# A change to a kernel

A Trainium2 kernel in raw Bass. Each change is traced through the code before it is run; then its result is given, and at the end why.

## The inputs

From the reference program:

~~~python
D_MODEL = 1024
BATCH = 1
SEQ = 512
DEPTH = 1
DEC_BATCH = 8
DEC_SEQ = 4
PAST_LEN = 256
PAGE_SIZE = 128
GDN_HEADS = 8
GDN_HEAD_DIM = 64
GDN_WIDTH = GDN_HEADS * GDN_HEAD_DIM
CONV_WIDTH = 4
CONV_DIM = 3 * GDN_WIDTH
GDN_CHUNK = 64
FOX_HEADS = 8
FOX_HEAD_DIM = 64
FOX_WIDTH = FOX_HEADS * FOX_HEAD_DIM
Q_BLOCK = 128
N_EXPERTS = 64
N_GROUPS = 8
TOPK_GROUPS = 4
TOP_K = 8
EXPERT_FF = 256
SHARED_FF = 256
ROUTED_SCALE = 2.5
DEEPNORM_ALPHA = (2.0 * DEPTH) ** 0.25
DEEPNORM_BETA = (8.0 * DEPTH) ** -0.25
LN_EPS = 1e-5
RMS_EPS = 1e-6
IN_SIZES = (CONV_DIM, GDN_WIDTH, GDN_HEADS, GDN_HEADS, FOX_WIDTH, FOX_WIDTH, FOX_WIDTH, FOX_HEADS, D_MODEL, D_MODEL)
N_IN = sum(IN_SIZES)
kernel_name = 'hybrid_gdn_fox_moe_deepnorm_adaln_step'
~~~

The reference program's inputs, by name, type and shape:

~~~text
x_prompt: float32 [1, 512, 1024]
x_sample: float32 [8, 4, 1024]
c_prompt: float32 [1, 1024]
c_sample: float32 [8, 1024]
cache_k: float32 [1, 20, 128, 8, 64]
cache_v: float32 [1, 20, 128, 8, 64]
cache_logf: float32 [1, 20, 128, 8]
state_ssm: float32 [1, 8, 8, 64, 64]
state_conv: float32 [1, 8, 3, 1536]
page_table: int32 [8, 2]
w_ada: float32 [1, 1024, 6144]
b_ada: float32 [1, 6144]
w_in: float32 [1, 1024, 5656]
conv_w: float32 [1, 4, 1536]
gdn_a_log: float32 [1, 8]
gdn_dt_bias: float32 [1, 8]
gdn_norm_g: float32 [1, 64]
fox_f_bias: float32 [1, 8]
w_branch_a: float32 [1, 512, 1024]
w_branch_b: float32 [1, 512, 1024]
w_out: float32 [1, 1024, 1024]
ln1_g: float32 [1, 1024]
ln1_b: float32 [1, 1024]
w_router: float32 [1, 1024, 64]
router_bias: float32 [1, 64]
w_gate: float32 [1, 64, 1024, 256]
w_up: float32 [1, 64, 1024, 256]
w_down: float32 [1, 64, 256, 1024]
ws_gate: float32 [1, 1024, 256]
ws_up: float32 [1, 1024, 256]
ws_down: float32 [1, 256, 1024]
ln2_g: float32 [1, 1024]
ln2_b: float32 [1, 1024]
~~~

## The kernel

This version passes the check below. Parts that the changes do not touch are left out, as marked.

~~~python
import numpy as np
import concourse.bass as bass
from concourse import mybir
F32 = mybir.dt.float32
I32 = mybir.dt.int32
U32 = mybir.dt.uint32
ALU = mybir.AluOpType
ACT = mybir.ActivationFunctionType
AX = mybir.AxisListType
P = 128
D = 1024
KD = D // P
SEQ = 512
DB, DS = 8, 4
NS_TOK = DB * DS
PT = SEQ // P
NT = PT + 1
TOK = SEQ + NS_TOK
HALF = TOK // 2
TOKS = [P] * PT + [NS_TOK]
H, HD = 8, 64
W = H * HD
CW = W // P
# ... lines 24 to 27 left out
ALPHA = 2.0 ** 0.25
# ... lines 29 to 32 left out
QUAD = 32
# ... lines 34 to 74 left out
class Tick:
# ... lines 76 to 79 left out
    def inc(self, ins, by=1):
        ins.then_inc(self.sem, by)
        self.n += by
        return self.n
def chained(eng, tick):
    def run(ins):
        eng.wait_ge(tick.sem, tick.inc(ins))
    return run
def build(nc, A, O):
    Tick.live.clear()
    sb = nc.alloc_sbuf_tensor("arena", [P, 53200], F32)
    bank = [nc.alloc_psum_tensor(f"bank{i}", [P, 512], F32) for i in range(8)]
# ... lines 92 to 107 left out
    def done(tick, ins):
        nc.vector.wait_ge(tick.sem, tick.inc(ins))
# ... lines 110 to 113 left out
    hT = at(X0 + 5120, KD, TOK)
# ... lines 115 to 123 left out
    ident, causneg, cumU, ones = const(P), const(P), const(P), const(P)
# ... lines 125 to 150 left out
    MOD_ORDER = (0, 2, 1, 3)
# ... lines 152 to 164 left out
    def send_until(sp, n):
        while sent[0] < min(n, len(stream)):
            i = sent[0]
            src, cols = stream[i]
# ... lines 169 to 183 left out
    vch, ach, gch = Tick(nc, "vector_step"), Tick(nc, "scalar_step"), Tick(nc, "pool_step")
    stored = Tick(nc, "outputs_stored")
    kept += [*loaded, *later_in, *proj_in, vch, ach, gch, stored]
# ... lines 187 to 196 left out
    def mod_product(pe, i, out):
        w = arrived(pe, i)
        for k in range(KD):
            q = slice(QUAD * (k % 4), QUAD * (k % 4) + QUAD)
            mm = nc.tensor.matmul(out[q, :], cT[:, k, :], w[:, k, :], start=k < 4, stop=k >= 4)
        return mm
    with nc.Block() as block:
        @block.gpsimd
        def _(pool):
# ... lines 206 to 212 left out
            fill(ident, (1.0, 0.0), (eq, 0, 1, [[-1, P]]))
            const_done.inc(pool.memset(ones, 1.0))
            fill(sel9, (0.0, 1.0), *((ne, -QUAD * j, 1, [[-1, DB + 1]]) for j in range(4)))
            fill(selP, (0.0, 1.0), *((ne, -QUAD * j, 1, [[0, P]]) for j in range(4)))
            fill(selS.rearrange("p (b t) -> p b t", b=DB), (0.0, 1.0), *((ne, -QUAD * j - 1, 1, [[-1, DB], [0, DS]]) for j in range(4)))
# ... lines 218 to 246 left out
        def _(act):
# ... lines 248 to 253 left out
            for t in range(NT):
                n = TOKS[t]
                for half in range(2):
                    act.wait_ge(xT_mm.sem, 2 * t + half + 1)
                    src = bank[4 + (2 * t + half) % 4][:, 0:4 * n].rearrange("p (k n) -> p k n", k=4)
                    xT_sb.inc(nc.scalar.copy(hT[:, 4 * half:4 * half + 4, t * P:t * P + n], src))
# ... lines 260 to 267 left out
        def _(pe):
            pe.wait_ge(cload.sem, 32)
            pe.wait_ge(const_done.sem, 1)
            for k in range(KD):
                mm = nc.tensor.transpose(bank[4][:, k * 9:k * 9 + 9], call[:, k * P:(k + 1) * P], ident[0:DB + 1, 0:DB + 1])
# ... lines 273 to 277 left out
            def modT_product(i):
                pe.wait_ge(mod_sb.sem, i + 1)
                for k in range(4):
                    cols = slice(512 * MOD_ORDER[i] + P * k, 512 * MOD_ORDER[i] + P * k + P)
                    mm = nc.tensor.matmul(bank[4 + i][:, 9 * k:9 * k + 9], modb[:, cols], sel9, start=True, stop=True)
# ... lines 283 to 285 left out
            for t in range(NT):
                n = TOKS[t]
                for half in range(2):
# ... lines 289 to 291 left out
                    for k in range(4):
                        kk = 4 * half + k
                        mm = nc.tensor.transpose(bank[4 + j % 4][:, k * n:(k + 1) * n], x_tm[0:n, t, kk * P:(kk + 1) * P], ident[0:n, 0:n])
# ... lines 295 to 308 left out
        def _(dve):
            step = chained(dve, vch)
# ... lines 311 to 324 left out
            def modulate(g):
                for kk in range(4 * g, 4 * g + 4):
                    run = hT[:, kk, 0:SEQ]
                    step(nc.vector.tensor_scalar(run, run, modT[:, KD + kk, 0:1], modT[:, kk, 0:1], ALU.mult, ALU.add))
                seqs = hT[:, 4 * g:4 * g + 4, SEQ:TOK].rearrange("p k (b t) -> p k b t", b=DB)
# ... lines 330 to 344 left out
    fq, fk = at(T1, CW, TOK), at(T1 + 2176, CW, TOK)
    k_tm, v_tm = at(T1 + 4352, NT, W), at(T1 + 6912, NT, W)
# ... lines 347 to 349 left out
    fv_mm, fv_sb = Tick(nc, "fox_v_product"), Tick(nc, "fox_v_copied")
    sm_mm, gate_y, gate_l = Tick(nc, "gates_product"), Tick(nc, "gates_y"), Tick(nc, "gates_log")
    lf_done = Tick(nc, "logf_done")
    ktm_mm, ktm_sb = Tick(nc, "k_rows_in_psum"), Tick(nc, "k_rows_copied")
    nF_mm, nF_sb = Tick(nc, "forget_sum"), Tick(nc, "forget_sum_copied")
    lf_load = Tick(nc, "past_logf_loaded")
    def feature_major(w, m, rhs, pair, kt=KD):
        for i in range(2):
            for k in range(kt):
                mm = nc.tensor.matmul(pair[i][:, 0:HALF], w[:, k, m * P:(m + 1) * P],
                                      rhs[:, k, i * HALF:(i + 1) * HALF], start=k == 0, stop=k == kt - 1)
        return mm
    def token_major(out, t, lhs, w, cols, kt=KD):
        n = TOKS[t]
        for k in range(kt):
            mm = nc.tensor.matmul(out, lhs[:, k, t * P:t * P + n], w[:, k, cols], start=k == 0, stop=k == kt - 1)
        return mm
    with nc.Block() as block:
        @block.tensor
        def _(pe):
            w = arrived(pe, 4)
            for m in range(CW):
                mm = feature_major(w, m, hT, bank[2 * m:2 * m + 2])
                fq_mm.inc(mm)
            read_by(4, fq_mm)
            w = arrived(pe, 5)
            for m in range(CW):
                pe.wait_ge(fq_sb.sem, m + 1)
                mm = feature_major(w, m, hT, bank[2 * m:2 * m + 2])
                fk_mm.inc(mm)
            read_by(5, fk_mm)
            w = arrived(pe, 6)
            for t in range(NT):
                pe.wait_ge(fk_sb.sem, t // 2 + 1)
                mm = token_major(bank[t][0:TOKS[t], :], t, hT, w, slice(0, W))
                fv_mm.inc(mm)
            read_by(6, fv_mm)
            pe.wait_ge(small.sem, 96)
            pe.wait_ge(fk_sb.sem, CW)
            for t in range(NT):
                mm = token_major(bank[7][0:TOKS[t], 24 * t:24 * t + 24], t, hT, w24, slice(0, 24))
            sm_mm.inc(mm)
            for t in range(NT):
                pe.wait_ge(fv_sb.sem, t + 1)
                n = TOKS[t]
                for cc in range(CW):
                    mm = nc.tensor.transpose(bank[t][0:n, cc * P:(cc + 1) * P], fk[:, cc, t * P:t * P + n], ident)
# ... lines 397 to 404 left out
        def _(sp):
# ... lines 406 to 412 left out
            sp.wait_ge(fv_sb.sem, NT)
            vp = A["v_prompt"][0, 0].rearrange("(t p) h d -> p t (h d)", p=P)
            stored.inc(sp.dma_start(vp, v_tm[:, 0:PT, :]), 16)
            stored.inc(sp.dma_start(A["v_sample"][0].rearrange("b t h d -> (b t) (h d)"), v_tm[0:NS_TOK, PT, :]), 16)
# ... lines 417 to 420 left out
        def _(act):
            step = chained(act, ach)
            for m in range(CW):
                act.wait_ge(fq_mm.sem, m + 1)
                step(nc.scalar.mul(fq[:, m, 0:HALF], bank[2 * m][:, 0:HALF], SCALE))
                fq_sb.inc(nc.scalar.mul(fq[:, m, HALF:TOK], bank[2 * m + 1][:, 0:HALF], SCALE))
            for t in range(NT):
                act.wait_ge(fv_mm.sem, t + 1)
                fv_sb.inc(nc.scalar.copy(v_tm[0:TOKS[t], t, :], bank[t][0:TOKS[t], :]))
            act.wait_ge(gate_y.sem, 1)
            step(nc.scalar.activation(spt[:, 0], sm, ACT.Abs))
            step(nc.scalar.activation(spt[:, 1], spt[:, 0], ACT.Exp, scale=-1.0))
            step(nc.scalar.activation(nega, nega, ACT.Exp))
            gate_l.inc(nc.scalar.activation(spt[:, 0, :, 0:H], sm[:, :, 0:H], ACT.Exp, scale=-1.0))
            act.wait_ge(gate_y.sem, 2)
            gate_l.inc(nc.scalar.activation(spt[:, 2], spt[:, 1], ACT.Ln))
            act.wait_ge(nF_mm.sem, 1)
            step(nc.scalar.mul(nF[:, 0:SEQ], bank[5][0:H, :], -1.0))
            nF_sb.inc(nc.scalar.mul(nF[:, SEQ:TOK], bank[6][0:H, 0:NS_TOK], -1.0))
        @block.vector
        def _(dve):
            step = chained(dve, vch)
            for m in range(CW):
                dve.wait_ge(fk_mm.sem, m + 1)
                step(nc.vector.tensor_copy(fk[:, m, 0:HALF], bank[2 * m][:, 0:HALF]))
                fk_sb.inc(nc.vector.tensor_copy(fk[:, m, HALF:TOK], bank[2 * m + 1][:, 0:HALF]))
# ... lines 447 to 460 left out
            for t in range(NT):
                dve.wait_ge(ktm_mm.sem, t + 1)
                n = TOKS[t]
# ... lines 464 to 466 left out
    o_rows = at(T2 + 1400, W)
    KV = [at(a, 2 * NPG, W) for a in (T2 + 2000, T2 + 4048, X0 + 13696)]
# ... lines 469 to 475 left out
    PRE = CONV - 1 + SEQ
    NH = DB * (CONV - 1)
    qkv_tm, z_tm = at(0, NT, 3 * W), at(T1 + 4352, NT, W)
    pre = [at(X0 + 9472 + 572 * i, PRE + SAMP) for i in range(2)]
    post, post_s = [at(X0 + 10616, SEQ), at(X0 + 4096, SEQ)], at(7680, CT, NS_TOK)
    hist, histT = at(T2 + 6096, 3 * W, p=NH + CONV), at(T1 + 11520, CT, NH + CONV)
    cnew = at(T1 + 11892, CT, CONV - 1 + NH)
    hist_load, row_zero, conv_sum, conv_act = (Tick(nc, n) for n in ("history_loaded", "rows_zeroed", "conv_summed", "conv_silu"))
    conv_e, conv_th = at(T2 + 6096, TOK), Tick(nc, "conv_tanh")
# ... lines 485 to 504 left out
    def read(group, ins):
        bank_read[group_at[group][0]].inc(ins)
# ... lines 507 to 511 left out
    def projection(pe, m, half, part, ring):
        g = ("in", m, half)
        if part == 0:
# ... lines 515 to 519 left out
        for k in range(4 * part, 4 * part + 4):
            mm = nc.tensor.matmul(out[:, 0:HALF], w[:, k, (m % 4) * P:(m % 4 + 1) * P], hT[:, k, half * HALF:(half + 1) * HALF],
                                  start=k == 0, stop=k == KD - 1)
        if part:
            close_bank(g, mm)
    def gate_z(pe, t, part, ring):
        g, n = ("z", t), TOKS[t]
        if part == 0:
# ... lines 528 to 531 left out
        for k in range(2 * part, 2 * part + 2):
            mm = nc.tensor.matmul(out[0:n, :], hT[:, k, t * P:t * P + n], w[:, k, :], start=k == 0, stop=k == KD - 1)
        if part == 3:
            close_bank(g, mm)
    def conv_rows(pe, m, ring):
        pe.wait_ge(conv_act.sem, m + 1)
        out = open_bank(pe, ("rows", m), ring)
        for t in range(PT):
            mm = nc.tensor.transpose(out[:, t * P:(t + 1) * P], post[m % 2][:, t * P:(t + 1) * P], ident)
        close_bank(("rows", m), mm)
    def sample_rows(pe, i, ring):
        pe.wait_ge(conv_act.sem, 4 * i + 4)
        out = open_bank(pe, ("sample rows", i), ring)
        for j in range(4):
            mm = nc.tensor.transpose(out[0:NS_TOK, j * P:(j + 1) * P], post_s[:, 4 * i + j, :], ident)
        close_bank(("sample rows", i), mm)
    def conv_in(act, m, half):
        run, seqs = windows(pre[m % 2])
        src = filled(act, ("in", m, half))
        if half == 0:
            if m >= 2:
                act.wait_ge(conv_sum.sem, m - 1)
            read(("in", m, 0), nc.scalar.copy(run[:, CONV - 1:CONV - 1 + HALF], src[:, 0:HALF]))
            return
        step = chained(act, ach)
        step(nc.scalar.copy(run[:, CONV - 1 + HALF:PRE], src[:, 0:SEQ - HALF]))
        step(nc.scalar.copy(seqs[:, :, 0:CONV - 1], histT[:, m, 0:NH].rearrange("p (b i) -> p b i", b=DB)))
        read(("in", m, 1), nc.scalar.copy(seqs[:, :, CONV - 1:], src[:, SEQ - HALF:HALF].rearrange("p (b t) -> p b t", b=DB)))
    def conv_silu(act, m):
        act.wait_ge(conv_sum.sem, m + 1)
        ach.inc(nc.scalar.activation(post[m % 2], post[m % 2], ACT.Silu))
        conv_act.inc(nc.scalar.activation(post_s[:, m, :], post_s[:, m, :], ACT.Silu))
    def conv_tanh(act, m):
# ... lines 565 to 567 left out
        ach.inc(nc.scalar.activation(conv_e[:, 0:SEQ], post[m % 2], ACT.Tanh))
        conv_th.inc(nc.scalar.activation(conv_e[:, SEQ:TOK], post_s[:, m, :], ACT.Tanh))
    def conv_gate(dve, m):
        step = chained(dve, vch)
        dve.wait_ge(conv_th.sem, m + 1)
        step(nc.vector.scalar_tensor_tensor(post[m % 2], conv_e[:, 0:SEQ], 1.0, post[m % 2], ALU.add, ALU.mult))
        done(conv_act, nc.vector.scalar_tensor_tensor(post_s[:, m, :], conv_e[:, SEQ:TOK], 1.0, post_s[:, m, :], ALU.add, ALU.mult))
    def conv_part(dve, m, i):
        step = chained(dve, vch)
# ... lines 577 to 579 left out
        if i == 0:
# ... lines 581 to 585 left out
            step(nc.vector.tensor_copy(cnew[:, m, 0:CONV - 1], run[:, SEQ:PRE]))
            step(nc.vector.tensor_copy(cnew[:, m, CONV - 1:].rearrange("p (b i) -> p b i", b=DB), seqs[:, :, DS:]))
            step(nc.vector.tensor_scalar(out, run[:, 0:SEQ], wi, None, ALU.mult))
            step(nc.vector.tensor_scalar(outs, seqs[:, :, 0:DS], wi, None, ALU.mult))
        else:
            step(nc.vector.scalar_tensor_tensor(out, run[:, i:i + SEQ], wi, out, ALU.mult, ALU.add))
            ins = nc.vector.scalar_tensor_tensor(outs, seqs[:, :, i:i + DS], wi, outs, ALU.mult, ALU.add)
            done(conv_sum, ins) if i == CONV - 1 else step(ins)
    def take_rows(dve, m):
        src = filled(dve, ("rows", m))
        read(("rows", m), nc.vector.tensor_copy(qkv_tm[:, 0:PT, m * P:(m + 1) * P], src.ap().rearrange("p (t n) -> p t n", t=PT)))
        was_read(dve, ("rows", m))
# ... lines 598 to 604 left out
    with nc.Block() as block:
        @block.tensor
        def _(pe):
            def scores(j):
# ... lines 609 to 611 left out
                n, r = P * (t + 1), slice(HD * (h % 2), HD * (h % 2) + HD)
# ... lines 613 to 670 left out
        def _(dve):
            step = chained(dve, vch)
            def normalise(t):
# ... lines 674 to 676 left out
                cols = slice(H * t, H * t + H)
# ... lines 678 to 760 left out
    with nc.Block() as block:
# ... lines 762 to 846 left out
        def _(act):
            def take(b):
# ... lines 849 to 851 left out
                for i in range(2):
                    ins = nc.scalar.copy(kT[b % 2][:, 2 * i:2 * i + 2, :], bank[i].ap().rearrange("p (c n) -> p c n", c=2))
# ... lines 854 to 957 left out
    def later_piece(pe, p):
        kind = p[0]
        if kind == "gate":
            _, quarter, m, half, part = p
# ... lines 962 to 993 left out
    def later_out(act, place):
        while fill_rd.n < ends[place]:
# ... lines 996 to 999 left out
            if p[0] == "raw":
                if p[1]:
                    act.wait_ge(fill_mm.sem, GROUP_OF[("rows", p[1] - 1)] + 1)
# ... lines 1003 to 1092 left out
    S = at(T2 + 6656, CW, HD)
# ... lines 1094 to 1110 left out
    with nc.Block() as block:
# ... lines 1112 to 1201 left out
        def _(dve):
# ... lines 1203 to 1206 left out
            def scaled_rows(t, i):
# ... lines 1208 to 1213 left out
                ins = nc.vector.tensor_tensor(hd(out), x, wide(by[:, t, :]), ALU.mult)
# ... lines 1215 to 1227 left out
            for t in range(PT):
# ... lines 1229 to 1235 left out
                for i in range(4):
# ... lines 1237 to 1240 left out
                    ins = nc.vector.tensor_tensor(dec[:, hs, :], pair[:, :, 1, :], dec[:, hs, :], ALU.mult)
# ... lines 1242 to 1273 left out
        def _(act):
            step = chained(act, ach)
            for t in range(PT):
# ... lines 1277 to 1281 left out
                for i in range(4):
                    ins = nc.scalar.copy(trT[:, i], bank[i].ap().rearrange("p (c n) -> p c n", c=CW))
                    tr_sb.inc(ins) if i == 3 else step(ins)
                for h in range(H):
                    act.wait_ge(dec_sub.sem, 2 * t + h // 4 + 1)
                    ins = nc.scalar.activation(dec[:, h, :], bank[h // 4][:, (h % 4) * P:(h % 4 + 1) * P], ACT.Exp, bias=negG[:, t, h:h + 1])
# ... lines 1288 to 1311 left out
        def _(sp):
# ... lines 1313 to 1318 left out
            for half in range(2):
                r = slice(64 * half, 64 * half + 64)
# ... lines 1321 to 1331 left out
            for half in range(2):
                r = slice(64 * half, 64 * half + 64)
# ... lines 1334 to 1336 left out
            for b in range(DB):
                so_back.inc(sp.dma_start(qkv_tm[DS * b:DS * b + DS, PT, 0:W].rearrange("p (h d) -> p h d", h=H),
# ... lines 1339 to 1349 left out
        def _(pool):
# ... lines 1351 to 1355 left out
            for half in range(2):
                r = slice(64 * half, 64 * half + 64)
# ... lines 1358 to 1361 left out
            TT, TS = nc.gpsimd.tensor_tensor, nc.gpsimd.tensor_scalar
            def sum_keys(out):
                n = HD // 2
                while n >= 1:
                    dst = stmp[:, 0:n, :] if n > 1 else out.unsqueeze(1)
                    step(TT(dst, stmp[:, 0:n, :], stmp[:, n:2 * n, :], ALU.add))
                    n //= 2
            for t in range(DS):
                kt, qt = sx[:, t, 1, :], sx[:, t, 0, :]
                step(TT(stmp, sS, over_v(kt), ALU.mult))
                sum_keys(skv)
                step(TS(skv, skv, snab[:, t:t + 1], None, ALU.mult))
                step(TT(skv, skv, sv[:, t, :], ALU.add))
                step(TS(skv, skv, sab[:, t, 0:1], None, ALU.mult))
                step(TT(stmp, over_v(kt), skv.unsqueeze(1).to_broadcast([P, HD, 32]), ALU.mult))
                step(TS(sS, sS, sab[:, t, 1:2], None, ALU.mult))
                step(TT(sS, sS, stmp, ALU.add))
                step(TT(stmp, sS, over_v(qt), ALU.mult))
                sum_keys(so[:, t, :])
            srec.inc(nc.gpsimd.tensor_copy(skv, so[:, 0, :]))
    wo = at(T1 + 6912, KD, 512), at(0, KD, 512)
# ... lines 1383 to 1385 left out
    sqt = at(T2 + 512, W)
    ro = at(T2 + 1600, NT, H)
    on = [at(T2 + 1700 + 512 * i, W) for i in range(2)]
    ro_sum, ro_root, on_done, onT_mm, onT_sb = (Tick(nc, n) for n in (
        "out_squares_summed", "out_norms_rooted", "gated_out_done", "gated_outT_in_psum", "gated_outT_copied"))
    with nc.Block() as block:
        @block.vector
        def _(dve):
            step = chained(dve, vch)
            hd = lambda v: v.rearrange("p (h d) -> p h d", h=H)
            dve.wait_ge(so_back.sem, so_back.n)
            for t in range(NT):
                x = qkv_tm[:, t, 0:W]
# ... lines 1399 to 1403 left out
            for t in range(NT):
# ... lines 1405 to 1407 left out
                step(nc.vector.tensor_tensor(hd(o), hd(qkv_tm[:, t, 0:W]), ro[:, t, :].unsqueeze(2).to_broadcast([P, H, HD]), ALU.mult))
                done(on_done, nc.vector.tensor_tensor(o, o, z_tm[:, t, :], ALU.mult))
        @block.tensor
        def _(pe):
            for t in range(NT):
                n = TOKS[t]
# ... lines 1414 to 1420 left out
                for cc in range(CW):
                    mm = nc.tensor.transpose(bank[t % 2][:, cc * n:(cc + 1) * n], on[t % 2][0:n, cc * P:(cc + 1) * P], ident[0:n, 0:n])
                onT_mm.inc(mm)
        @block.scalar
        def _(act):
            act.wait_ge(ro_sum.sem, 1)
            ro_root.inc(nc.scalar.activation(ro, ro, ACT.Sqrt))
            for t in range(NT):
                n = TOKS[t]
                act.wait_ge(onT_mm.sem, t + 1)
                onT_sb.inc(nc.scalar.copy(oTa[:, :, t * P:t * P + n], bank[t % 2][:, 0:CW * n].rearrange("p (c n) -> p c n", c=CW)))
        @block.sync
        def _(sp):
# ... lines 1434 to 1436 left out
            wo_in[0].inc(sp.dma_start(wo[0], wo_v[:, :, 0:512]), 16)
# ... lines 1438 to 1469 left out
    h2_d = nc.dram_tensor("h2_rows", (TOK, D), F32).ap()
    y_d = nc.dram_tensor("expert_rows", (TOK * TOPK, D), F32).ap()
# ... lines 1472 to 1478 left out
    def load_mod(eng, dst, i, tick):
        cols = slice(D * i, D * i + D)
        tick.inc(eng.dma_start(dst[:, 0, :], mod_d[0:1, cols].broadcast_to([P, D])), 16)
        tick.inc(eng.dma_start(dst[0:NS_TOK, 1, :], mod_d[1:1 + NS_TOK, cols]), 16)
    mT = at(T2, KD, TOK)
    ta, tb = (at(T2 + 4352 + TOK * i, TOK) for i in range(2))
    NG = 2
    sg = [at(T2 + 4352 + 2 * TOK * (1 + i), 2, TOK) for i in range(NG)]
    gate_in = [Tick(nc, f"gate_logits_loaded{i}") for i in range(NG)]
    sg_done, ta_done, tb_done = (Tick(nc, n) for n in ("gates_sigmoid", "branch_a_gated", "branch_b_gated"))
    with nc.Block() as block:
        @block.tensor
        def _(pe):
            pe.wait_ge(branch_in[0].sem, 16)
            for m in range(KD):
                for w, tick, free, rhs, b0 in ((wba, ya_mm, ta_done, oTa, 0), (wbb, yb_mm, tb_done, oTb, 4)):
                    if w is wbb and m < 2:
                        continue
                    b = b0 + 2 * (m % 2)
                    if m >= 2:
                        pe.wait_ge(free.sem, m - 1)
                    tick.inc(feature_major(w, m, rhs, bank[b:b + 2], CW))
        @block.gpsimd
        def _(pool):
            step = chained(pool, gch)
            fl = dict(allow_small_or_imprecise_dtypes=True)
            fill_done.inc(pool.memset(filler, float(FILL)))
            step(pool.memset(at(T2 + 7616, END - T2 - 7616), 0.0))
            step(pool.iota(iotaE, pattern=[[1, E]], base=0, channel_multiplier=0, **fl))
            step(pool.iota(iotap, pattern=[[1, 1]], base=0, channel_multiplier=1, **fl))
            step(pool.iota(ebase, pattern=[[LC, E]], base=1, channel_multiplier=0, **fl))
            step(pool.iota(tokval[:, 0:PT, :], pattern=[[P * TOPK, PT], [1, TOPK]], base=0, channel_multiplier=TOPK, **fl))
            step(pool.iota(tokval[:, PT, :], pattern=[[1, TOPK]], base=SEQ * TOPK, channel_multiplier=TOPK, **fl))
# ... lines 1512 to 1515 left out
            step(pool.affine_select(out=c4, in_=c4, compare_op=ALU.is_ge, fill=0.0, base=-1, pattern=[[0, 4], [1, QUAD]], channel_multiplier=-1))
            for rows, cap in ((E, 32.0), (SMALL, 64.0), (WIDE, 96.0), (THREE, 128.0), (HEAVY, 192.0)):
                step(pool.memset(caps[0:rows], cap))
        @block.sync
        def _(sp):
            for m in range(KD):
# ... lines 1522 to 1524 left out
                if m == 1:
                    wo_in[1].inc(sp.dma_start(wo[1], wo_v[:, :, 512:1024]), 16)
        @block.scalar
        def _(act):
            step = chained(act, ach)
# ... lines 1530 to 1543 left out
        def _(dve):
            step = chained(dve, vch)
            def later_modulation(step_of):
                i, part = divmod(step_of, 3)
                n = (P, NS_TOK)[i]
                if part == 0:
# ... lines 1550 to 1553 left out
                elif part == 1:
# ... lines 1555 to 1558 left out
            def sample_token_values():
                dve.wait_ge(gch.sem, gch.n)
                for q in range(1, 4):
                    rows = tokval[QUAD * q:QUAD * q + QUAD, PT, :]
                    tokval_made.inc(nc.vector.tensor_scalar(rows, rows, float(2 * q - QUAD * TOPK * q), None, ALU.add))
            for m in range(KD):
                dve.wait_ge(sg_done.sem, m + 1)
                for i, (y, out, b0, tick) in enumerate(((ya_mm, ta, 0, ta_done), (yb_mm, tb, 4, tb_done))):
# ... lines 1567 to 1570 left out
                    done(tick, nc.vector.tensor_tensor(out[:, HALF:TOK], bank[b + 1][:, 0:HALF], g[:, HALF:TOK], ALU.mult))
                step(nc.vector.tensor_tensor(mT[:, m, :], ta, tb, ALU.add))
# ... lines 1573 to 1575 left out
    gtb, lng, lnb = at(X0 + 13568, 2, D), at(X0 + 11520, D), at(X0 + 12544, D)
# ... lines 1577 to 1584 left out
    wo_mm, wo_read, var_done, root_done, x1_done = (Tick(nc, n) for n in (
# ... lines 1586 to 1594 left out
        both = gate_up_slot(n)
# ... lines 1596 to 1612 left out
    twice, quad = at(X0 + 13568, 2, 64, p=E), at(X0 + 13696, 4, QUAD, p=E)
# ... lines 1614 to 1660 left out
    def gather_rows(into, rows):
        return nc.gpsimd.indirect_dma_start(out=into, out_offset=None, in_=h2_d, in_offset=bass.IndirectOffsetOnAxis(ap=rows, axis=0),
                                            bounds_check=TOK - 1, oob_is_err=False)
    def scatter_rows(rows, of):
        return nc.gpsimd.indirect_dma_start(out=y_d, out_offset=bass.IndirectOffsetOnAxis(ap=rows, axis=0), in_=of, in_offset=None,
                                            bounds_check=TOK * TOPK - 1, oob_is_err=False)
    def transpose_rows(half, of):
        for k in range(4):
            kk = 4 * half + k
            mm = nc.tensor.transpose(bank[half][:, k * P:(k + 1) * P], of[:, kk * P:(kk + 1) * P], ident)
        return mm
    def gate_up(out, x, parts):
        for k in range(KD):
            for rows, n in parts:
                mm = nc.tensor.matmul(out[rows].rearrange("p (a n) -> p a n", a=2), x[:, k, rows], gate_up_slot(n)[:, :, k, :],
                                      start=k == 0, stop=k == KD - 1)
        return mm
    def down_half(out, half, h, parts):
        for k in range(2):
            for rows, n in parts:
                mm = nc.tensor.matmul(out[rows, :], h[:, k, rows], down_slot(n)[:, k, 512 * half:512 * half + 512], start=k == 0, stop=k == 1)
        return mm
    one = [(slice(0, P), 0)]
# ... lines 1684 to 1692 left out
    with nc.Block() as block:
        @block.sync
        def _(sp):
            for dst, name in ((ws[0][:, 0], "ws_gate"), (ws[0][:, 1], "ws_up"), (ws[1], "ws_down")):
                shw.inc(sp.dma_start(dst, A[name][0].rearrange("(p k) n -> p k n", p=P)), 16)
            for t in range(NT):
                sp.wait_ge(h2_done.sem, t + 1)
                h2_store.inc(sp.dma_start(h2_d[P * t:P * t + TOKS[t], :], h2[0:TOKS[t]]), 16)
# ... lines 1701 to 1719 left out
            for t in TAIL:
                n = TOKS[t]
                if t == PT:
                    src = y_d[SEQ * TOPK:TOK * TOPK, :].rearrange("(i q c) d -> q i (c d)", q=4, c=2)
                    for q in range(4):
                        y_ld[t][0].inc(sp.dma_start(rows_s[QUAD * q:QUAD * q + QUAD].rearrange("p c d -> p (c d)"), src[q]), 16)
# ... lines 1726 to 1729 left out
            for i, t in enumerate(TAIL):
                sp.wait_ge(y_done.sem, i + 1)
                out = A["y_prompt"][0, P * t:P * t + P, :] if t < PT else A["y_sample"].rearrange("b t d -> (b t) d")
                stored.inc(sp.dma_start(out, x_tm[0:TOKS[t], t, :]), 16)
            sp.wait_ge(stored.sem, stored.n)
        @block.tensor
        def _(pe):
            def out_rows(t, *halves):
                for half in halves:
                    if t:
                        pe.wait_ge(wo_read.sem, 2 * (t - 1) + half + 1)
                    if t == 0:
                        pe.wait_ge(wo_in[half].sem, 16)
                    wo_mm.inc(token_major(bank[half][0:TOKS[t], :], t, mT, wo[half], slice(0, 512)))
            def h2_transposes(t):
                n = TOKS[t]
                pe.wait_ge(h2_done.sem, t + 1)
                for half in range(2):
                    if t:
                        pe.wait_ge(h2T_sb.sem, 2 * (t - 1) + half + 1)
                    for k in range(4):
                        kk = 4 * half + k
                        mm = nc.tensor.transpose(bank[2 + half][:, k * n:(k + 1) * n], h2[0:n, kk * P:(kk + 1) * P], ident[0:n, 0:n])
                    h2T_mm.inc(mm)
            def logits(t):
# ... lines 1755 to 1760 left out
                if t < PT:
                    mm = token_major(out[:, 0:E], t, hT, wr, slice(0, E))
                else:
                    for k in range(KD):
                        for q in range(4):
                            mm = nc.tensor.matmul(out[QUAD * q:QUAD * q + QUAD, 0:E], hT[:, k, SEQ:TOK], wr[:, k, :],
                                                  start=k == 0, stop=k == KD - 1)
                lg_mm.inc(mm)
            def place(t):
                pe.wait_ge(sel_done.sem, t + 1)
                k = TOKS[t]
                out = bank[4 + t % 2]
                nc.tensor.matmul(out[:, E:2 * E], strictU if t < PT else cycU, selm[0:k, t, :], start=True, stop=True)
                pos_mm.inc(nc.tensor.matmul(out[:, 2 * E:3 * E], ones[0:k, :], selm[0:k, t, :], start=True, stop=True))
            def up(t):
                n = TOKS[t]
                if t >= 2:
                    pe.wait_ge(s_hid.sem, t - 1)
                else:
                    pe.wait_ge(wo_read.sem, 2 * NT)
# ... lines 1781 to 1783 left out
                for k in range(KD):
                    mm = nc.tensor.matmul(out, hT[:, k, t * P:t * P + n], ws[0][:, :, k, :], start=k == 0, stop=k == KD - 1)
                su_mm.inc(mm)
            def down(t):
                n = TOKS[t]
# ... lines 1789 to 1791 left out
                for k in range(2):
                    mm = nc.tensor.transpose(bank[6][:, k * n:(k + 1) * n], shS[t % 2][0:n].rearrange("p (f k) -> p k f", k=2)[:, k, :], ident[0:n, 0:n])
                sT_mm.inc(mm)
                pe.wait_ge(sT_sb.sem, t + 1)
                if t:
                    pe.wait_ge(s_fold.sem, t)
                else:
                    pe.wait_ge(h2T_sb.sem, 2 * NT)
                for half in range(2):
                    for k in range(2):
                        mm = nc.tensor.matmul(bank[2 + half][0:n, :], shT[:, k, 0:n], ws[1][:, k, 512 * half:512 * half + 512], start=k == 0, stop=k == 1)
                sd_mm.inc(mm)
            def counts():
                pe.wait_ge(tot_done.sem, 1)
                cnt_mm.inc(nc.tensor.matmul(bank[7][0:E, E:E + 1], base[0:1, :], ones[0:1, 0:1], start=True, stop=True))
            def sort():
                pe.wait_ge(hot_done.sem, 1)
                sort_mm.inc(nc.tensor.matmul(bank[7][0:E, 68:70], hot, nsort, start=True, stop=True))
            def overflow_sums():
                pe.wait_ge(over_done.sem, 1)
                nc.tensor.matmul(bank[7][0:E, 72:73], cumU[0:E, 0:E], over, start=True, stop=True)
                cum_mm.inc(nc.tensor.matmul(bank[7][0:E, 73:74], ones[0:E, 0:E], over, start=True, stop=True))
            def table():
                pe.wait_ge(row_done.sem, 1)
                tab_mm.inc(nc.tensor.matmul(bank[7][0:OVER, 76:78], m1s, ent, start=True, stop=True))
            def unit_rows():
                pe.wait_ge(dup_done.sem, 1)
                nc.tensor.transpose(bank[5][:, 0:E], ranked[:, 0:P], ident[0:E, 0:E])
                nc.tensor.transpose(bank[5][:, E:2 * E], twice.rearrange("p a n -> p (a n)"), ident[0:E, 0:E])
                nc.tensor.transpose(bank[5][:, 2 * E:3 * E], ranked[:, P:2 * P], ident[0:E, 0:E])
                unit_mm.inc(nc.tensor.transpose(bank[5][:, 3 * E:4 * E], quad.rearrange("p a n -> p (a n)"), ident[0:E, 0:E]))
            out_rows(0, 0, 1)
            out_rows(1, 0, 1)
            for t in range(PT - 1):
# ... lines 1826 to 1842 left out
            overflow_sums()
            down(1)
            table()
            unit_rows()
            up(3)
            down(2)
            up(4)
            down(3)
            down(4)
            def xT(u):
                pe.wait_ge(g_ld[u % RX].sem, 16 * (u // RX + 1))
                for half, free in enumerate((xt_a, xt_v)):
                    if u:
                        pe.wait_ge(free.sem, u)
                    transpose_rows(half, Xg[u % RX]).then_inc(xt_mm.sem, 1)
            def gate_up_of(u):
# ... lines 1859 to 1866 left out
            def hiddenT(u):
# ... lines 1868 to 1870 left out
                for k in range(2):
                    mm = nc.tensor.transpose(bank[4][:, k * P:(k + 1) * P], hid[u % 2].rearrange("p (f k) -> p k f", k=2)[:, k, :], ident)
# ... lines 1873 to 1898 left out
            def late(i):
# ... lines 1900 to 1907 left out
                for k in range(2):
                    mm = nc.tensor.transpose(bank[4][:, k * P:(k + 1) * P], hid[0].rearrange("p (f k) -> p k f", k=2)[:, k, :], ident)
# ... lines 1910 to 1915 left out
            for i, t in enumerate(TAIL):
                n = TOKS[t]
# ... lines 1918 to 1936 left out
        def _(act):
            load_mod(act, gtb, 0, gtb_load)
# ... lines 1939 to 1943 left out
            def deviation(t):
                act.wait_ge(var_done.sem, t + 1)
                v = stat[0:TOKS[t], 13:14]
                root_done.inc(nc.scalar.activation(v, v, ACT.Sqrt))
            def take_h2T(t):
                n = TOKS[t]
                for half in range(2):
                    act.wait_ge(h2T_mm.sem, 2 * t + half + 1)
                    src = bank[2 + half][:, 0:4 * n].rearrange("p (k n) -> p k n", k=4)
                    h2T_sb.inc(nc.scalar.copy(hT[:, 4 * half:4 * half + 4, t * P:t * P + n], src))
# ... lines 1954 to 1956 left out
            def shared_silu(t):
                n = TOKS[t]
# ... lines 1959 to 1962 left out
            def shared_hiddenT(t):
                n = TOKS[t]
# ... lines 1965 to 1967 left out
                sT_sb.inc(nc.scalar.copy(shT[:, :, 0:n], bank[6][:, 0:2 * n].rearrange("p (k n) -> p k n", k=2)))
# ... lines 1969 to 1993 left out
            def xT_low(u):
# ... lines 1995 to 1997 left out
                nc.scalar.copy(XT[u % 2][:, 0:4, :], bank[0].ap().rearrange("p (k n) -> p k n", k=4)).then_inc(xt_a.sem, 1)
# ... lines 1999 to 2003 left out
            def y_low(u):
# ... lines 2005 to 2007 left out
                nc.scalar.copy(Yb[u % RY][:, 0:512], bank[5][:, :]).then_inc(y_a.sem, 1)
# ... lines 2009 to 2020 left out
            def late(i):
                act.wait_ge(ov_xt.sem, i + 1)
                nc.scalar.copy(XT[0][:, 0:4, :], bank[0].ap().rearrange("p (k n) -> p k n", k=4)).then_inc(ov_xa.sem, 1)
# ... lines 2024 to 2026 left out
                nc.scalar.copy(Yb[0][:, 0:512], bank[5][:, :]).then_inc(ov_ya.sem, 1)
            late_units(act, "act", late)
            def diagonals(i):
                if i >= 2:
                    act.wait_ge(sum_mm.sem, i - 1)
                if TAIL[i] == PT:
                    for c in range(2):
                        for q in range(4):
                            rows = slice(QUAD * q, QUAD * q + QUAD)
                            diag_done.inc(nc.scalar.mul(diag[c][rows, 0:QUAD], ident[rows, rows], gates[rows, PT, 2 * q + c:2 * q + c + 1]))
                    return
                for k in range(NPE):
                    diag_done.inc(nc.scalar.mul(diag[NPE * (i % 2) + k], ident, gates[:, TAIL[i], k:k + 1]))
            def root(i):
                act.wait_ge(var2.sem, i + 1)
                v = st2[i % 2][0:TOKS[TAIL[i]], 13:14]
# ... lines 2043 to 2104 left out
        def _(dve):
            step = chained(dve, vch)
            TT, TS, STT = nc.vector.tensor_tensor, nc.vector.tensor_scalar, nc.vector.scalar_tensor_tensor
            def add_gate_bias(load, gate, bias):
                dve.wait_ge(load.sem, 48)
                for i, m in enumerate((P, NS_TOK)):
                    done(gt_ready, TT(gate[0:m, i], gate[0:m, i], bias[0:m], ALU.add))
            def layernorm(t):
                n = TOKS[t]
                r, x = res[0:n], x_tm[0:n, t, :]
                if t == 0:
                    dve.wait_ge(x_back.sem, 32)
                    add_gate_bias(gtb_load, gtb, b_gt)
                for half in range(2):
                    dve.wait_ge(wo_mm.sem, 2 * t + half + 1)
                    cols = slice(512 * half, 512 * half + 512)
                    done(wo_read, TT(r[:, cols], bank[half][0:n, :], gtb[0:n, t // PT, cols], ALU.mult))
                step(STT(r, x, ALPHA, r, ALU.mult, ALU.add))
                for i in range(2):
                    step(nc.vector.bn_stats(stat[0:n, 6 * i:6 * i + 6], r[:, 512 * i:512 * i + 512]))
                step(nc.vector.bn_aggr(stat[0:n, 12:14], stat[0:n, 0:12]))
                done(var_done, TS(stat[0:n, 13:14], stat[0:n, 13:14], LN_EPS, None, ALU.add))
                dve.wait_ge(root_done.sem, t + 1)
                step(nc.vector.reciprocal(stat[0:n, 13:14], stat[0:n, 13:14]))
                step(TS(r, r, stat[0:n, 12:13], stat[0:n, 13:14], ALU.subtract, ALU.mult))
# ... lines 2130 to 2134 left out
                step(TT(out, by_k(r), by_k(mod_g[0:n, t // PT]), ALU.mult))
                done(h2_done, TT(out, out, by_k(mod_b[0:n, t // PT]), ALU.add))
                if t == 0:
                    dve.wait_ge(ln_load.sem, 32)
                step(TT(x, r, lng[0:n], ALU.mult))
                done(x1_done, TT(x, x, lnb[0:n], ALU.add))
            def choose(t):
# ... lines 2142 to 2145 left out
                step(TT(sbias[:, t, :], sig[:, t, :], rb, ALU.add))
                for g in range(8):
                    ins = nc.vector.max(m8[:, t, g, :], sbias[:, t, 8 * g:8 * g + 8])
                    step(ins) if g == 7 else vch.inc(ins)
                step(TT(gsc[:, t, :], m8[:, t, :, 0], m8[:, t, :, 1], ALU.add))
                other, own = gsc[:, t, :].unsqueeze(1).to_broadcast([P, 8, 8]), gsc[:, t, :].unsqueeze(2).to_broadcast([P, 8, 8])
                step(TT(eqm[:, t], other, own, ALU.is_equal))
                step(TT(eqm[:, t], eqm[:, t], ltg, ALU.mult))
                step(TT(gt8[:, t], other, own, ALU.is_gt))
                step(TT(eqm[:, t], eqm[:, t], gt8[:, t], ALU.add))
# ... lines 2156 to 2159 left out
                step(TT(g8(msk), g8(sbias), rank8[:, t, :].unsqueeze(2).to_broadcast([P, 8, 8]), ALU.add))
# ... lines 2161 to 2163 left out
            def address(t):
# ... lines 2165 to 2167 left out
                step(TT(key[:, t, :], got[:, 0:E], before_, ALU.add))
                step(TT(key[:, t, :], key[:, t, :], selm[:, t, :], ALU.mult))
# ... lines 2170 to 2172 left out
                else:
                    for q in range(4):
                        rows = slice(QUAD * q, QUAD * q + QUAD)
                        ins = TS(adi[rows, t, 0:2], a8[rows, t, 2 * q:2 * q + 2], -1.0, None, ALU.add)
                        done(addr_done, ins) if q == 3 else vch.inc(ins)
                done(pos_rd, TT(base, got[:, E:2 * E], before_, ALU.add))
            def shared_hidden(t):
                n = TOKS[t]
                dve.wait_ge(s_silu.sem, t + 1)
                h = shS[t % 2][0:n]
                s_hid.inc(TT(h, h, bank[t % 2][0:n, FF:2 * FF], ALU.mult))
            def shared_fold(t):
                n = TOKS[t]
                dve.wait_ge(sd_mm.sem, t + 1)
                for half in range(2):
                    cols = slice(512 * half, 512 * half + 512)
                    x = x_tm[0:n, t, cols]
                    step(TT(shD[0:n], bank[2 + half][0:n, :], gt2b[0:n, t // PT, cols], ALU.mult))
                    ins = STT(x, x, ALPHA, shD[0:n], ALU.mult, ALU.add)
                    done(s_fold, ins) if half else step(ins)
            def totals():
                done(tot_done, TT(base, base, ebase, ALU.subtract))
# ... lines 2195 to 2205 left out
            def order_and_excess():
# ... lines 2207 to 2209 left out
                step(TT(excess, by_rank[:, 1:2], caps, ALU.subtract))
                step(TS(over, excess, 0.0, None, ALU.is_gt))
                for m in range(1, TOK // P):
                    ins = STT(over, excess, float(P * m), over, ALU.is_gt, ALU.add)
                    done(over_done, ins) if m == TOK // P - 1 else step(ins)
            def overflow_rows():
# ... lines 2216 to 2219 left out
                step(TT(sums[:, 0:1], sums[:, 0:1], over, ALU.subtract))
                step(TS(m1s, ids, sums[:, 0:1], None, ALU.is_ge))
                step(TT(m1s, m1s, m2s, ALU.subtract))
# ... lines 2223 to 2231 left out
            def gate_sums():
                step(TT(scr5, sig, selm, ALU.mult))
# ... lines 2234 to 2240 left out
            def gate_values(t):
                for k in range(TOPK):
                    step(STT(junk, iotaE, idxf[:, t, k:k + 1], sig[:, t, :], ALU.is_equal, ALU.mult, accum_out=sk[:, t, k:k + 1]))
                ins = TS(gates[:, t, :], sk[:, t, :], wsum[:, t:t + 1], None, ALU.mult)
                done(gates_done, ins) if t == NT - 1 else step(ins)
            def unit_indices():
                dve.wait_ge(lists_in.sem, 16)
                step(nc.vector.tensor_copy(quad, ranked[:, 0:QUAD].unsqueeze(1).to_broadcast([E, 4, QUAD])))
# ... lines 2249 to 2251 left out
                low, high, last = slice(0, 64), slice(64, P), slice(96, P)
# ... lines 2253 to 2346 left out
            for i, t in enumerate(TAIL):
# ... lines 2348 to 2353 left out
                for half in range(2):
                    cols = slice(512 * half, 512 * half + 512)
                    if t == PT:
                        ins = TT(a[:, cols], bank[2 * (i % 2) + half][0:n, :], gt2b[0:n, 1, cols], ALU.mult)
                        done(sum_rd, ins) if half else step(ins)
                        continue
                    ins = STT(a[:, cols], rows8[t][1][0:n, 3, cols], gate(7), bank[2 * (i % 2) + half][0:n, :], ALU.mult, ALU.add)
# ... lines 2361 to 2395 left out
~~~

## The check

Each version is built for the chip and then run in the instruction-level simulator with its race detector on. The run must end, and the outputs must be finite and agree with the reference within bounds. A version can fail by a data race, a semaphore race, a deadlock, NaN or inf, wrong values, a read of memory that it has not written, or a refusal by the build. The simulator fills memory that was never written with NaN and refuses most reads of bytes that still belong to an earlier tile.

## Change 1, to the kernel above

~~~diff
--- before.py
+++ after.py
@@ -364,6 +364,9 @@
         for k in range(kt):
             mm = nc.tensor.matmul(out, lhs[:, k, t * P:t * P + n], w[:, k, cols], start=k == 0, stop=k == kt - 1)
         return mm
+    def keep_warm(out, n):
+        for _ in range(n):
+            nc.tensor.matmul(out, ident, ident, start=True, stop=True)
     with nc.Block() as block:
         @block.tensor
         def _(pe):
@@ -1498,6 +1501,7 @@
                     if m >= 2:
                         pe.wait_ge(free.sem, m - 1)
                     tick.inc(feature_major(w, m, rhs, bank[b:b + 2], CW))
+            keep_warm(bank[0][:, 384:512], 8)
         @block.gpsimd
         def _(pool):
             step = chained(pool, gch)
@@ -1767,6 +1771,8 @@
                                                   start=k == 0, stop=k == KD - 1)
                 lg_mm.inc(mm)
             def place(t):
+                if t < 3:
+                    keep_warm(bank[7][:, 384:512], 4)
                 pe.wait_ge(sel_done.sem, t + 1)
                 k = TOKS[t]
                 out = bank[4 + t % 2]
@@ -1802,9 +1808,11 @@
                         mm = nc.tensor.matmul(bank[2 + half][0:n, :], shT[:, k, 0:n], ws[1][:, k, 512 * half:512 * half + 512], start=k == 0, stop=k == 1)
                 sd_mm.inc(mm)
             def counts():
+                keep_warm(bank[7][:, 384:512], 5)
                 pe.wait_ge(tot_done.sem, 1)
                 cnt_mm.inc(nc.tensor.matmul(bank[7][0:E, E:E + 1], base[0:1, :], ones[0:1, 0:1], start=True, stop=True))
             def sort():
+                keep_warm(bank[7][:, 384:512], 5)
                 pe.wait_ge(hot_done.sem, 1)
                 sort_mm.inc(nc.tensor.matmul(bank[7][0:E, 68:70], hot, nsort, start=True, stop=True))
             def overflow_sums():
@@ -1815,6 +1823,7 @@
                 pe.wait_ge(row_done.sem, 1)
                 tab_mm.inc(nc.tensor.matmul(bank[7][0:OVER, 76:78], m1s, ent, start=True, stop=True))
             def unit_rows():
+                keep_warm(bank[7][:, 384:512], 12)
                 pe.wait_ge(dup_done.sem, 1)
                 nc.tensor.transpose(bank[5][:, 0:E], ranked[:, 0:P], ident[0:E, 0:E])
                 nc.tensor.transpose(bank[5][:, E:2 * E], twice.rearrange("p a n -> p (a n)"), ident[0:E, 0:E])
@@ -1848,6 +1857,7 @@
             down(2)
             up(4)
             down(3)
+            keep_warm(bank[7][:, 384:512], 6)
             down(4)
             def xT(u):
                 pe.wait_ge(g_ld[u % RX].sem, 16 * (u // RX + 1))
~~~

### Trace

1. The diff, hunk by hunk.
   - The helper `keep_warm(out, n)` issues n fp32 matmuls of `ident` by `ident`, each with start and stop set. It contains no wait and no increment.
   - Branch block, after the m loop: 8 of them into `bank[0][:, 384:512]`.
   - `place(t)`, t < 3: 4 into `bank[7][:, 384:512]`, before the `sel_done` wait.
   - `counts`: 5 into bank 7, before the `tot_done` wait.
   - `sort`: 5 into bank 7, before the `hot_done` wait.
   - `unit_rows`: 12 into bank 7, before the `dup_done` wait.
   - Before `down(4)`: 6 into bank 7.

2. Are the operands legal? `ident` is `const(P)`, fp32, 128 by 128. The output is 128 partitions by 128 columns. In bytes it covers 1536 to 2048 of the bank, so it stays inside one bank. TensorE reads SBUF and writes PSUM. `ident` is still needed afterwards by `transpose_rows` and `diagonals`, so it is live at every call. This closes.

3. Do the values change? Branch products occupy columns 0:HALF, with HALF = 544 / 2 = 272, below 384. In bank 7 the printed results lie at E (64), 68:70, 72:74 and 76:78. No data byte is overwritten. The start flag clears written-bits over the whole bank, so an open group would be harmed. Every `feature_major` group ends with `stop=k == kt - 1` before the helper runs, and the printed bank 7 products are single matmuls with start and stop. TensorE matmuls complete in program order. The values close as unchanged.

4. Do semaphore counts change? The helper increments nothing. `tick.inc(feature_major(...))` still attaches to the real product. No existing wait changes, so no cycle and no new semaphore race arises.

5. Branch block: does every reader of bank 0 finish before the helper? The bank is `b = b0 + 2 * (m % 2)`.
   - m = 0: branch a fills banks 0 and 1, with no wait on a free tick.
   - m = 2: the same banks, after `pe.wait_ge(free.sem, m - 1)`, meaning `ta_done` >= 1.
   - m = 6: banks 0 and 1 again, after `ta_done` >= 5, which covers the m = 4 read.
   - m = 7: banks 2 and 3, after `ta_done` >= 6. That covers Vector's reads through m = 5. Branch b waits for `tb_done` >= 6, also m = 5.

   The m = 6 read of bank 0 is released by `ya_mm` and signalled complete by `ta_done` = 7. PE never waits for 7 before `keep_warm(bank[0][:, 384:512], 8)`. Any block-end join comes after the helper. The write therefore has no order against Vector's m = 6 read of bank 0.

6. Does column separation close that? The Trainium skill's PSUM page says two engines on the same bank and 32-partition quadrant collide even at disjoint columns, and tells the author to guard by bank and quadrant. The product and the helper output both cover all 128 partitions, hence all four quadrants. Columns 384:512 against 0:272 give no protection. PE performs three more products between the m = 6 branch a product and the helper, which makes overlap less likely in time, but elapsed time is not an ordering.

7. `place`, t = 0, 1, 2: the real products go to `bank[4 + t % 2]`, while the helper touches bank 7. Other bank 7 activity at those calls is in omitted lines, so nothing is concluded here.

8. `counts`, then `sort`: `cnt_mm` releases a consumer of `bank[7][0:E, E:E + 1]`, whose lines are omitted. `sort` used to wait for `hot_done` before touching bank 7. The helper now runs before that wait, so the old guard no longer covers the new write. Whether an omitted wait intervenes is not shown.

9. `table`, then `unit_rows`: these calls are adjacent. `tab_mm.inc(...)` publishes `bank[7][0:OVER, 76:78]`, and the next PE work is 12 writes to bank 7 without a wait. GpSimd and DMA cannot read PSUM, so the table's consumer must be Vector or Scalar, although its line is omitted. Once released, it has no protection from the helper: `dup_done` is waited only afterwards. This is a second bank conflict of the same kind, and closer in time than step 5.

10. The six matmuls before `down(4)` also precede any later reuse of bank 7 on PE. Whether the table read is finished by then: `unit_rows` has already waited for `dup_done`, which presumably depends on the table, but the chain is omitted. No finding rests on it.

11. Ranking: the branch-block conflict comes first in program order and is proved by printed counts, with 6 waited and 7 needed. The `unit_rows` conflict follows, with a tighter window. Both leave values and synchronization counts intact but break bank ownership. The forecast is a race report for unordered PSUM bank access, most likely at the first site; the remaining doubt is whether the detector treats disjoint columns of one bank as a conflict.

Verdict before the run: it fails with a data race (chance of passing: 23 in 100).

### Result

The version failed with a data race.

~~~text
PsumBankConflict: PSUM bank conflict (core 0): PE WRITE(bank0) and the earlier DVE READ(bank0) both use PSUM bank 0, partitions 0-31, and nothing orders them: the earlier instruction is DVE instruction #626 and engine PE is only synchronized with DVE instructions through #622.
Prior Instruction I-7179 : DVE TensorTensor wait:S[branch_a_product]>=7 out=[dt.float32@arena_set+49829:[[53200, 128], [1, 272]]] in=[dt.float32@bank0_set:[[512, 128], [1, 272]], dt.float32@arena_set+50917:[[53200, 128], [1, 272]]] op=AluOpType.mult  update:S[vector_step]++1
Current Instruction I-6990 :  PE Matmult out=[dt.float32@bank0_set+384:[[512, 128], [1, 128]]] in=[dt.float32@arena_set+40448:[[53200, 128], [1, 128]], dt.float32@arena_set+40448:[[53200, 128], [1, 128]]] start_tensor_calc=True stop_tensor_calc=True tile_size=(128, 128) tile_position=(0, 0) 
~~~

## Trying a fix

Step 5 found this fault: DVE #626, the m = 6 branch a product waiting branch_a_product >= 7, reads bank0 columns 0:272, while PE knows DVE only through #622 when I-6990 writes bank0 from column 384. Step 9's `unit_rows` and step 8's `sort` repeat the slip in bank 7.

~~~diff
--- before.py
+++ after.py
@@ -1502,4 +1502,5 @@
                         pe.wait_ge(free.sem, m - 1)
                     tick.inc(feature_major(w, m, rhs, bank[b:b + 2], CW))
+            pe.wait_ge(ta_done.sem, KD - 1)
             keep_warm(bank[0][:, 384:512], 8)
         @block.gpsimd
@@ -1813,5 +1814,5 @@
                 cnt_mm.inc(nc.tensor.matmul(bank[7][0:E, E:E + 1], base[0:1, :], ones[0:1, 0:1], start=True, stop=True))
             def sort():
-                keep_warm(bank[7][:, 384:512], 5)
+                keep_warm(bank[6][:, 384:512], 5)
                 pe.wait_ge(hot_done.sem, 1)
                 sort_mm.inc(nc.tensor.matmul(bank[7][0:E, 68:70], hot, nsort, start=True, stop=True))
@@ -1824,5 +1825,5 @@
                 tab_mm.inc(nc.tensor.matmul(bank[7][0:OVER, 76:78], m1s, ent, start=True, stop=True))
             def unit_rows():
-                keep_warm(bank[7][:, 384:512], 12)
+                keep_warm(bank[6][:, 384:512], 12)
                 pe.wait_ge(dup_done.sem, 1)
                 nc.tensor.transpose(bank[5][:, 0:E], ranked[:, 0:P], ident[0:E, 0:E])
@@ -1858,5 +1859,5 @@
             up(4)
             down(3)
-            keep_warm(bank[7][:, 384:512], 6)
+            keep_warm(bank[6][:, 384:512], 6)
             down(4)
             def xT(u):
~~~

`ta_done` >= 7 comes after both m = 6 reads, and Vector needs no later PE product to reach it, so no cycle arises. In the last block, printed bank 6 writes occur only in `down`, which waits for `sT_sb` of its own tile, so the Act read is over before each moved helper. No count changes. What remains is an omitted user of bank 6, or of bank 7 near `place` and `counts`. Chance of passing: 88 in 100.

The patched version passed the check.

The run confirms that the wait on `ta_done` closes the reported conflict; the patched version was not run on a chip. The patch cures the fault and keeps every helper call, but the eight branch-block matmuls can no longer overlap Vector's m = 6 branch a reads. The cause's "repeat the slip in bank 7" is a guess: the readers are in left-out lines, and no run tested the three bank 6 hunks alone.

## Why change 1 failed

The line at fault is `keep_warm(bank[0][:, 384:512], 8)`, placed after the m loop with no wait in front. The deciding rule, in the Trainium skill's PSUM page, is that ownership goes by bank and 32-partition quadrant, whatever the columns.

Before the change nothing in that loop wrote bank 0 after its m = 6 product.

A chip could be harmed too: the skill gives PSUM_COLLISION, status 1004 and wrong read data when such accesses overlap. Three products come between, so overlap depends on timing; not run on a chip.

The trace in hindsight. Step 5 decided it, and step 6 gave the rule. The doubt in step 11, whether disjoint columns of one bank count as a conflict, is settled: they do.

Step 3's "No data byte is overwritten" rests, for bank 7, on printed columns only. Its "the printed bank 7 products are single matmuls with start and stop" and its list of columns hold for the last block only: earlier printed blocks also put `token_major` and `feature_major` groups of several matmuls in bank 7, but those groups are closed before the helpers run. Steps 7, 8 and 10 stop at left-out lines. Step 9's "second bank conflict" is likely, but its reader is left out and the run ended at the first fault, so it was not tested. The patched version moves the calls of `sort`, `unit_rows` and the one before `down(4)` to bank 6, so its pass does not settle steps 8 to 10. It keeps bank 7 in `place` and `counts`, and passed with them.

To carry over. When matmuls are added to a PSUM bank that other engines use, count the PE waits already met against those engines' last read or write of that bank and quadrant; unused columns give no protection.
